# A change to a kernel

A Trainium2 kernel in raw Bass. Each change is traced through the code before it is run; then its result is given, and at the end why.

## The inputs

From the reference program:

~~~python
D_MODEL = 1024
BATCH = 1
SEQ = 512
DEPTH = 2
ATT_HEADS = 8
ATT_KV_HEADS = 2
HEAD_DIM = 64
IDX_HEADS = 8
IDX_DIM = 64
TOPK_MAX = 256
Q_BLOCK = 128
ROPE_THETA = 10000.0
RWKV_HEADS = 4
RWKV_HEAD = 64
RWKV_DECAY_LORA = 32
RWKV_A_LORA = 32
RWKV_MV_LORA = 32
RWKV_GATE_LORA = 64
RWKV_GN_EPS = 64e-5
GDN_HEADS = 4
GDN_HEAD = 64
GDN_CONV = 4
GDN_CHUNK = 64
D_FF = 2816
NORM_EPS = 1e-6
ATT_W = ATT_HEADS * HEAD_DIM
KV_W = ATT_KV_HEADS * HEAD_DIM
RWKV_W = RWKV_HEADS * RWKV_HEAD
GDN_W = GDN_HEADS * GDN_HEAD
MIX_W = ATT_W + RWKV_W + GDN_W
ATT_SPLITS = (ATT_W, KV_W, KV_W, IDX_HEADS * IDX_DIM, IDX_DIM, IDX_HEADS)
RWKV_SPLITS = (RWKV_W, RWKV_W, RWKV_W, RWKV_DECAY_LORA, RWKV_A_LORA, RWKV_GATE_LORA)
GDN_SPLITS = (GDN_W, GDN_W, GDN_W, GDN_W, GDN_HEADS, GDN_HEADS)
RWKV_IN = sum(RWKV_SPLITS)
GROUP_SPLITS = (sum(ATT_SPLITS), RWKV_IN, sum(GDN_SPLITS))
IN_W = sum(GROUP_SPLITS)
DEPTH_2 = 1
MEM_LEN = 256
EPS = 1e-6
FOX_HEADS = 8
FOX_HEAD_DIM = 64
TOP_K = 2
def setup_inputs(seed=0):
    out = dict(first_inputs(seed))
    for name, value in second_inputs(seed + 1).items():
        if name != "x":
            out[name + "_2"] = value
    return out
def setup_inputs(seed=0):
    import zlib
    import numpy as np
    out = dict(_drawn_inputs(seed))
    spreads = {}
    factors = {'att_q_norm': 7.054,
     'att_k_norm': 7.094,
     'rwkv_a0': 3.278,
     'rwkv_gn_w': 5.221,
     'rwkv_gn_b': 4.617,
     'rwkv_v0': 8.0,
     'rwkv_v_down': 7.445,
     'rwkv_v_up': 5.538,
     'gdn_o_norm': 4.659,
     'mem_norm_2': 8.0,
     'mix_norm_2': 4.607,
     'b_forget_2': 3.298,
     'w_alpha_up_2': 2.831,
     'b_alpha_2': 6.7,
     'fox_out_gain_2': 7.544,
     'gla_out_gain_2': 8.0,
     'cross_norm_2': 8.0,
     'moe_norm_2': 4.241,
     'b_router_group_2': 6.172,
     'b_router_expert_2': 28.024,
     'final_norm_2': 8.051}
    for name, (base, spread) in spreads.items():
        noise = np.random.default_rng([zlib.crc32(name.encode()), seed]).standard_normal(out[name].shape)
        drawn = base * np.exp(spread * noise) if base else spread * noise
        out[name] = jnp.asarray(drawn.astype(out[name].dtype))
    for name, factor in factors.items():
        out[name] = (out[name] * factor).astype(out[name].dtype)
    return out
~~~

## The kernel

This version passes the check below. Parts that the changes do not touch are left out, as marked.

~~~python
from contextlib import ExitStack
import concourse.bass as bass
from concourse import mybir
F32 = mybir.dt.float32
F32R = mybir.dt.float32r
U32 = mybir.dt.uint32
I32 = mybir.dt.int32
ALU = mybir.AluOpType
ACT = mybir.ActivationFunctionType
AX = mybir.AxisListType.X
P = 128
DEPTH, D, SEQ, D_FF = 2, 1024, 512, 2816
KC = D // P
NT = SEQ // P
# ... lines 15 to 26 left out
W_BUFS, LOOK, E_RING = 4, 3, 6
# ... lines 28 to 49 left out
    out, at = {}, 0
# ... lines 51 to 54 left out
CONST, NCONST = _columns([
    ("ident", P), ("ones", P), ("bones", P), ("rope", NT * 2 * HD), ("cmask", 4 * P), ("upper", P), ("lower", P),
    ("slower", P), ("supper", P), ("lev", 7 * P), ("levT", 7 * P), ("rank4", 4),
# ... lines 58 to 69 left out
    def step(self, *names):
        self.count += 1
        for name in names:
            assert name not in self.found, name
            self.found[name] = self.count
        return self.sem, 1
    def at(self, *name):
        return self.sem, 1 if self.value is None else self.value[name]
# ... lines 78 to 82 left out
    def wait_ge(self, *a, **k):
        return self
# ... lines 85 to 104 left out
def sweep(ap, n):
    return ap.unsqueeze(1).to_broadcast([P, n, ap.shape[-1]])
def two(ap):
    return ap.rearrange("p (c t) -> p c t", c=2)
def flat(ap):
    return ap.rearrange("p c t -> p (c t)")
# ... lines 111 to 118 left out
def build(nc, x_in, mem_in, const_in, w1_in, w2_in, y_out):
    with ExitStack() as ctx:
# ... lines 121 to 137 left out
        bank = [ctx.enter_context(nc.psum_tensor(f"bank{n}", [P, 512], F32)) for n in range(8)]
# ... lines 139 to 153 left out
        col = sb("col", 320)
# ... lines 155 to 169 left out
        def C(name, n=None):
            a, w = CONST[name]
            return const[:, a:a + w] if n is None else const[:, a + n * P:a + (n + 1) * P]
# ... lines 173 to 186 left out
        ident, ones, bones = C("ident"), C("ones"), C("bones")
# ... lines 188 to 206 left out
        for at, n, who in ((0, 17, pe), (17, 4, dve), (21, 2, dve), (23, 2, dve), (25, 1, pe)):
# ... lines 208 to 292 left out
        def mean_pe(e, tag, out):
            e.wait_ge(*pool.at("sum", tag, KC - 2))
            e.wait_ge(*act.at("square", tag, KC - 1))
            for t in range(NT):
                for n, part in enumerate((SUM, LAST)):
                    made = e.matmul(out[:, t:t + 1], part[:, t * P:(t + 1) * P], ones[:, 0:1], start=n == 0, stop=n == 1)
# ... lines 299 to 312 left out
        def norm_pe(e, tag, before=None):
            if before is not None:
                first = norm_order[tag][0]
                e.wait_ge(*dve.at("res", *before, first))
                for _ in range(2):
                    e.matmul(bank[first][:, :], ones, C("cmask"), start=True, stop=True)
# ... lines 319 to 474 left out
        def ffn_steps(key):
            for part, pairs in enumerate(FFN_PARTS):
                k, kd = part_slots(key, part)
                for i in range(3 * pairs):
                    gate = i // 2 if i < 2 * pairs and i % 2 else None
                    up = i // 2 - 1 if i and i <= 2 * pairs and i % 2 == 0 else None
                    more = k + i + 1 if i < 3 * pairs - 1 else part_slots(key, 1)[0] if part == 0 else None
                    yield (key, part), k, i, more, gate, up, i == 3 * pairs - 1
        def ffn_act(e, key, more_after):
            for unit, k, i, more, gate, up, end in ffn_steps(key):
                if more is None:
                    more = more_after
                if more is not None:
                    split_act(e, more)
# ... lines 489 to 495 left out
        def ffn_dve(e, key, more_after, nxt=None, gains=None):
            for unit, k, i, more, gate, up, end in ffn_steps(key):
# ... lines 498 to 500 left out
                if more is None:
                    more = more_after
                if more is not None:
                    split_dve(e, more)
# ... lines 505 to 538 left out
        def out_act(e, tag, k, count, more, done, ahead=0, begun=0):
# ... lines 540 to 549 left out
            if more is not None:
                split_act(e, more)
        def out_dve(e, tag, k, count, more, order, ahead=0, key=None, gains=None, ready=None, begun=0):
# ... lines 553 to 558 left out
            if more is not None:
                split_dve(e, more)
# ... lines 561 to 723 left out
        def inverse_dve(e, tag, R, B, part):
            for lv in range(1, 7):
                yield
                yield
                for i in range(2):
# ... lines 729 to 731 left out
                    e.copy_predicated(dst, sweep(C(mask, lv), 4).bitcast(U32), heads4(B[i][:, :])).then_inc(
# ... lines 733 to 737 left out
        def identities_pool(e, tag, R, part, ready):
            for wait in ready:
                e.wait_ge(*wait)
            for i in range(2):
                e.tensor_copy(R.T[:, i], sweep(ident, 4)).then_inc(*pool.step())
                e.tensor_copy(R.Tt[:, 2 * part + i], sweep(ident, 4)).then_inc(
# ... lines 744 to 882 left out
        def rwkv_room(l, A, S):
# ... lines 884 to 895 left out
            spilled = flat(xT)
            R.e_pos, R.e_neg, R.e_prev = (spilled[:, n * 2 * SEQ:(n + 1) * 2 * SEQ] for n in range(3))
            R.At, R.Bt, R.Kt, R.Rt = R.e_prev, flat(R.a_), R.e_neg, R.e_pos
            R.v_tok, R.b_tok, R.k_tok = (flat(x).rearrange("p (t n) -> p t n", t=NT) for x in (R.r_, R.k_, R.kk))
            free = flat(R.v_)
# ... lines 901 to 917 left out
        def masked(e, dst, b, mask, *name):
            for half in range(2):
                e.tensor_tensor(dst[:, 2 * half:2 * half + 2, :], pair(b[half]), sweep(mask, 2), ALU.mult).then_inc(
                    *dve.step(*([name] if half else [])))
        def first_level(e, dst, b, mask, *name):
            for half in range(2):
                e.copy_predicated(dst[:, 2 * half:2 * half + 2, :], sweep(mask, 2).bitcast(U32), pair(b[half])).then_inc(
# ... lines 925 to 927 left out
        def rwkv_pe(e, R):
# ... lines 929 to 966 left out
            for n, src in enumerate((flat(R.v_), R.Bt, R.Kt)):
# ... lines 968 to 1053 left out
        def rwkv_act(e, R):
# ... lines 1055 to 1088 left out
            e.activation(R.e_prev, R.e_prev, ACT.Exp).then_inc(*act.step(("e_prev", l)))
            e.activation(R.e_pos, R.cm, ACT.Exp).then_inc(*act.step(("e_pos", l)))
            e.activation(R.e_neg, R.cm, ACT.Exp, scale=-1.0).then_inc(*act.step(("e_neg", l)))
            e.activation(R.mid, R.mid, ACT.Exp).then_inc(*act.step(("mid", l)))
            e.activation(R.end, tiles(R.cm)[:, :, P - 1], ACT.Exp).then_inc(*act.step(("end", l)))
# ... lines 1094 to 1127 left out
        def rwkv_dve(e, R):
# ... lines 1129 to 1172 left out
            ldf = flat(R.ld)
            for n in range(8):
                e.tensor_tensor_scan(R.cm[:, n * P:(n + 1) * P], ones, ldf[:, n * P:(n + 1) * P], 0.0, ALU.mult,
# ... lines 1176 to 1185 left out
            af, kf, kkf, rf = flat(R.a_), flat(R.k_), flat(R.kk), flat(R.r_)
# ... lines 1187 to 1208 left out
            for part in range(2):
                for i in range(2):
# ... lines 1211 to 1214 left out
                    first_level(e, R.T[:, i], B, C("lev", 0), "T0", l, q)
                    yield
                    e.wait_ge(*pe.at("BA", l, q))
                    first_level(e, R.Tt[:, q], B, C("levT", 0), "start", tag, q)
# ... lines 1219 to 1221 left out
            for q in range(NT):
                for n, (mask, dst) in enumerate((("supper", R.AK), ("upper", R.RB), ("upper", R.RK))):
# ... lines 1224 to 1226 left out
                    masked(e, dst, B, C(mask), ("AK", "RB", "RK")[n], l, q)
# ... lines 1228 to 1269 left out
        def delta_room(l, A, S):
# ... lines 1271 to 1278 left out
            stat = col[:, 0:256].rearrange("p (n t h) -> p n t h", n=16, h=4)
            R.beta, R.g, R.gcum, R.egc, R.w_, R.x_, R.y4, R.nb, R.nbe, R.gl = (stat[:, n] for n in range(10))
            R.ea, R.stat = col[:, 256:260], col[:, 260:276]
            spilled = flat(xT)
            R.k_tok = spilled[:, 6 * SEQ:8 * SEQ].rearrange("p (t n) -> p t n", t=NT)
            R.vb = flat(R.v_).rearrange("p (t n) -> p t n", t=NT)
            projected = flat(xn)
# ... lines 1286 to 1295 left out
        def delta_pe(e, R):
            l, B, W = R.l, R.B, R.W
            tag = ("delta", l)
            qf, kf, vf = flat(R.q_), flat(R.k_), flat(R.v_)
# ... lines 1300 to 1308 left out
            e.matmul(B[0][:, 0:16], C("upper"), R.g, start=True, stop=True)
            e.matmul(B[0][:, 16:32], ones, R.g, start=True, stop=True).then_inc(*pe.step(("gc", l)))
# ... lines 1311 to 1324 left out
            for part in range(2):
                for i in range(2):
# ... lines 1327 to 1334 left out
                    for h in range(4):
                        made = e.matmul(R.D4[:, h * P:(h + 1) * P], R.g[:, q, h:h + 1].to_broadcast([P, P]), C("upper"),
# ... lines 1337 to 1360 left out
            for c in range(2):
                e.wait_ge(*dve.at("T", tag, 6, NT - 1))
                for q in range(NT):
                    for half in range(2):
                        h = 2 * half + c
                        made = e.matmul(B[c][half_of(half), q * P:(q + 1) * P],
                                        R.g[:, q, h:h + 1].to_broadcast([P, HD]), C("upper"), start=True, stop=True)
# ... lines 1368 to 1414 left out
        def delta_act(e, R):
# ... lines 1416 to 1430 left out
            e.activation(R.x_, R.x_, ACT.Exp).then_inc(*act.step())
            own(e, act)
            e.activation(R.x_, R.x_, ACT.Ln, bias=1.0).then_inc(*act.step())
            e.activation(R.ea, par1("a_log"), ACT.Exp).then_inc(*act.step(("softplus", l)))
# ... lines 1435 to 1437 left out
            e.activation(R.egc, R.gcum, ACT.Exp).then_inc(*act.step())
            e.activation(R.x_, R.x_, ACT.Exp).then_inc(*act.step())
            e.activation(R.gl, R.gl, ACT.Exp).then_inc(*act.step(("gl", l)))
# ... lines 1441 to 1450 left out
            for part in range(2):
                for i in range(2):
                    q = 2 * part + i
                    e.wait_ge(*dve.at("dec", l, q))
                    e.activation(R.dec, R.dec, ACT.Exp, scale=-1.0).then_inc(*act.step(("dec", l, q)))
# ... lines 1456 to 1466 left out
            for c in range(2):
                e.wait_ge(*pe.at("q_decay", l, c))
                e.activation(W[c], B[c][:, :], ACT.Exp).then_inc(*act.step(("q_decay", l, c)))
# ... lines 1470 to 1485 left out
        def delta_dve(e, R):
# ... lines 1487 to 1502 left out
            e.tensor_tensor(R.g, R.small[:, :, 12:16], sweep(par1("dt_bias"), NT), ALU.add).then_inc(*dve.step())
# ... lines 1504 to 1514 left out
            e.scalar_tensor_tensor(out=R.g, in0=R.w_, scalar=-1.0, in1=sweep(R.ea, NT), op0=ALU.mult,
# ... lines 1516 to 1519 left out
            e.tensor_copy(flat(R.gcum), B[0][:, 0:16]).then_inc(*dve.step())
            e.tensor_copy(flat(R.gl), B[0][:, 16:32]).then_inc(*dve.step())
# ... lines 1522 to 1539 left out
            for part in range(2):
                for i in range(2):
# ... lines 1542 to 1552 left out
                    e.tensor_tensor(R.dec, R.dec, sweep(C("lower"), 4), ALU.mult).then_inc(*dve.step())
# ... lines 1554 to 1570 left out
                    e.copy_predicated(R.T[:, i], sweep(C("lev", 0), 4).bitcast(U32), R.low).then_inc(*dve.step())
                    e.wait_ge(*act.at("Lt", l, q))
                    e.copy_predicated(R.Tt[:, q], sweep(C("levT", 0), 4).bitcast(U32), R.Lt[:, i]).then_inc(
# ... lines 1574 to 1617 left out
        def attention_room(l, A):
# ... lines 1619 to 1630 left out
            S.work = [S.late[:, 0:20 * HD], flat(mixed[:, 0:4, :])[:, 0:20 * HD]]
# ... lines 1632 to 1634 left out
            S.rope = C("rope").rearrange("p (t n) -> p t n", t=NT)
# ... lines 1636 to 1719 left out
        def attention_act(e, M, blocks, first, scale):
            tag, n = M.tag, len(blocks)
            for i in range(n + 2):
# ... lines 1723 to 1727 left out
                if i < n:
# ... lines 1729 to 1732 left out
                    if b.mask is None:
                        if g >= 2:
                            e.wait_ge(*pe.at("turn", tag, g - 2))
                        e.activation(p_row, M.SCORES[:, :b.width], ACT.Exp, bias=nm, scale=scale if b.scale is None else b.scale,
                                     accum_out=sm).then_inc(*act.step(("exp", tag, g), ("read", tag, g)))
                    else:
                        e.activation(p_row, p_row, ACT.Exp, bias=nm, scale=scale, accum_out=sm).then_inc(
# ... lines 1740 to 1801 left out
        def dsa_act(e, S):
# ... lines 1803 to 1813 left out
            e.activation(flat(S.stat), flat(S.stat), ACT.Sqrt, bias=eps[:, 0:1], scale=1.0 / HD).then_inc(
# ... lines 1815 to 1852 left out
        def dsa_pool(e, S):
            l = S.l
            for t in range(NT):
# ... lines 1856 to 1862 left out
                e.tensor_tensor(w3[:, :, 0:32], S.heads[:, t, :, 32:64], sweep(sin[:, 0:32], 20), ALU.mult).then_inc(
                    *pool.step())
                e.tensor_tensor(w3[:, :, 32:64], S.heads[:, t, :, 0:32], sweep(sin[:, 32:64], 20), ALU.mult).then_inc(
# ... lines 1866 to 1869 left out
        def dsa_dve(e, S):
# ... lines 1871 to 1877 left out
            e.reciprocal(flat(S.stat), flat(S.stat)).then_inc(*dve.step())
# ... lines 1879 to 1886 left out
            for t in range(NT):
# ... lines 1888 to 1893 left out
                e.tensor_tensor(S.o3, S.heads[:, t], sweep(S.rope[:, t, 0:HD], 20), ALU.mult).then_inc(*dve.step())
# ... lines 1895 to 1902 left out
            for q in range(NT):
                w = P * (q + 1)
                mask = C("cmask")[:, 4 * P - w:4 * P]
                keep, score, spare = S.keeps[q % 2][:, 0:w], S.score[:, :w], S.spare[:, :w]
                if q > 0:
# ... lines 1908 to 1931 left out
                    e.tensor_scalar(keep, score, S.thr, None, ALU.is_gt).then_inc(*dve.step())
# ... lines 1933 to 1939 left out
                    e.tensor_tensor_scan(spare, ones[:, 0:1].to_broadcast([P, w]), score, 0.0, ALU.mult,
# ... lines 1941 to 1978 left out
        def gla_room(F):
# ... lines 1980 to 1991 left out
            G.end, G.stat = col[:, 0:8], col2[:, 24:28]
# ... lines 1993 to 2085 left out
        def second_dve(e, F, G, N):
# ... lines 2087 to 2090 left out
            for n in range(4):
                e.wait_ge(*act.at("in2", G_GLA + n))
                e.tensor_scalar(G.gate[:, n, :], G.gate[:, n, :], par2("gla_gain")[:, n:n + 1], None, ALU.mult).then_inc(
                    *dve.step(*([("gates",)] if n == 3 else [])))
# ... lines 2095 to 2097 left out
        def tile_unit_pe(e, tag, q, wrk, heads, sums, stat, b, free):
# ... lines 2099 to 2102 left out
            for c in range(4):
                made = e.matmul(sums[:, n * c:n * c + n], wrk[:, c * P:(c + 1) * P], bones[:, 0:P:HD] if n == 2 else
                                ones[:, 0:1], start=True, stop=True)
# ... lines 2106 to 2142 left out
        def log_sigmoid_act(e, tag, s1):
            e.wait_ge(*dve.at("minus_abs", tag))
            e.activation(s1, s1, ACT.Exp).then_inc(*act.step())
            own(e, act)
            e.activation(s1, s1, ACT.Ln, bias=1.0).then_inc(*act.step(("log", tag)))
        def fox_blocks(F):
            blocks = []
            for q in range(NT):
                w = P * (q + 1)
                for h in range(8):
                    part = slice(HD * (h % 2), HD * (h % 2) + HD)
                    blocks.append(Block(
                        w, [(F.q_[part, h // 2, q * P:(q + 1) * P], F.k_[part, h // 2, 0:w]),
                            (ident[:, h:h + 1].to_broadcast([P, P]), F.cf[:, 0:w])],
                        C("cmask")[:, 4 * P - w:4 * P], lambda s, c=h // 2: F.v[:, s, c * P:(c + 1) * P], part,
# ... lines 2158 to 2187 left out
        def fox_dve(e, F):
# ... lines 2189 to 2192 left out
            e.tensor_tensor_scan(s1, ones[0:8, 0:1].to_broadcast([8, SEQ]), cf, 0.0, ALU.mult, ALU.add).then_inc(
# ... lines 2194 to 2279 left out
        def gla_act(e, G):
# ... lines 2281 to 2285 left out
            e.activation(G.ek, G.ek, ACT.Exp).then_inc(*act.step())
            e.activation(G.end, G.end, ACT.Exp).then_inc(*act.step(("to_end",)))
# ... lines 2288 to 2295 left out
            for lv in range(7):
                late, early = split_view(G.eq, lv)[:, :, 1, :], split_view(G.ek, lv)[:, :, 0, :]
                e.wait_ge(*dve.at("gap", lv, 0))
                e.activation(late, late, ACT.Exp).then_inc(*act.step(("gap", lv, 0)))
                e.wait_ge(*dve.at("gap", lv, 1))
                e.activation(early, early, ACT.Exp).then_inc(*act.step(("gap", lv, 1)))
# ... lines 2302 to 2305 left out
            e.activation(G.eq, G.cs, ACT.Exp).then_inc(*act.step(("q_decay",)))
# ... lines 2307 to 2316 left out
        def gla_dve(e, G):
# ... lines 2318 to 2326 left out
            for n in range(8):
                e.tensor_tensor_scan(cs[:, n * P:(n + 1) * P], ones, la[:, n * P:(n + 1) * P], 0.0, ALU.mult,
# ... lines 2329 to 2343 left out
            for q in range(NT):
                for half in range(2):
                    dst, src = pair_of(q, half)
                    e.wait_ge(*pe.at("pair", -1, q, half))
                    e.tensor_tensor(dst, src, sweep(ident, 2), ALU.mult).then_inc(*dve.step(("pair", -1, q, half)))
# ... lines 2349 to 2352 left out
            for lv in range(7):
# ... lines 2354 to 2371 left out
                mask = sweep(C("levT", lv), 2).bitcast(U32)
# ... lines 2373 to 2406 left out
        def memory_pe(e):
            for c in range(KC):
                e.wait_ge(*act.at("mem_sq", c))
                e.matmul(bank[4][:, :MEM], ones, tmp[2][:, c % 2 * MEM:(c % 2 + 1) * MEM], start=c == 0,
# ... lines 2411 to 2437 left out
                                           in1=rstd, op0=ALU.mult, op1=ALU.mult).then_inc(
                        *dve.step(*([("mem_normed",)] if c == KC - 1 else [])))
                yield
        def cross_room(F):
            X, A = Room(), Arena(4 * SLOT)
            X.k_, X.v = F.k_mem, F.v_mem
            X.q_ = A.take(4 * SEQ).rearrange("p (c t) -> p c t", c=4)
            X.plus, X.minus = col2[:, 100:104], col2[:, 104:108]
            X.attend = [softmax_room(("cross", n), A, banks, at) for n, banks, at in (
                (0, bank[5:8], 0), (1, bank[1:4], 8))]
            return X
        def cross_blocks(X, n):
            blocks = []
            for q in range(NT):
                for h in (n, n + 2):
                    b = Block(
                        MEM, [(X.q_[:, h, q * P:(q + 1) * P], X.k_[:, h, :])], None,
                        lambda s, h=h: X.v[:, s, h * P:(h + 1) * P], slice(0, P), mixed[:, h, q * P:(q + 1) * P])
                    b.scale, b.minus = X.plus[:, q:q + 1], X.minus[:, q:q + 1]
                    blocks.append(b)
            return blocks
        def cross_pe(e, X):
            gate_first_pe(e, "cross", XQ_AT, 0)
            gate_up_pe(e, XQ_AT + 1, 2, None)
            weave(*((1, attention_pe(e, X.attend[n], cross_blocks(X, n), 0, [act.at("cross_q", 3)])) for n in range(2)))
        def later(split, e, k):
            for _ in range(8):
                yield
            split(e, k)
        def cross_act(e, X):
            rows_act_in(e, "cross", par2("cross_norm"), [
                [dve.at("res", "mix2_out", 0, c)] + ([pe.at("down", ("mix2_out", 0), 7)] if c >= 6 else [])
                for c in range(KC)])
            split_act(e, XQ_AT + 1)
            root_act(e, "cross", side_of("cross"))
            for n in range(4):
                e.wait_ge(*pe.at("used", XQ_AT + n // 2))
                e.activation(X.q_[:, n, :], bank[n][:, :], ACT.Copy).then_inc(*act.step(("cross_q", n)))
                if n == 1:
                    split_act(e, XO_AT)
            weave(*((1, attention_act(e, X.attend[n], cross_blocks(X, n), 0, P ** -0.5)) for n in range(2)),
                  (1, later(split_act, e, XO_AT + 1)))
        def cross_dve(e, X):
            split_dve(e, XQ_AT + 1)
            root_dve(e, "cross")
            own(e, dve)
            e.tensor_scalar(X.plus, rstd_col, P ** -0.5, None, ALU.mult).then_inc(*dve.step())
            e.tensor_scalar(X.minus, rstd_col, -P ** -0.5, None, ALU.mult).then_inc(*dve.step())
            split_dve(e, XO_AT)
            weave(*((1, attention_dve(e, X.attend[n], cross_blocks(X, n), 0, P ** -0.5)) for n in range(2)),
                  (1, later(split_dve, e, XO_AT + 1)))
        ids_row, ids_slot = ids[:, 0:8], ids[:, 8:15]
        token_rows = flat(mixed).rearrange("p (t d) -> p t d", t=NT)
        picked = tmp[0][:, 0:128].rearrange("p (k t n) -> p k t n", k=2, t=NT)
        chosen = tmp[1][:, 0:64].rearrange("p (t n) -> p t n", t=NT)
        gate_of = col2[:, 0:8].rearrange("p (k t) -> p k t", k=2)
        moe_rows = [xn[:, (c + 4) % KC, :] for c in range(KC)]
        turned_banks = [1, 2, 3, 4, 5, 6]
        lev_at = CONST["lev"][0]
        x_tok = [C("rope"), C("cmask"), const[:, lev_at:lev_at + 512], const[:, lev_at + 512:lev_at + 1024],
                 v_first[:, 0:512], v_first[:, 512:1024], tmp[2][:, :], tmp[3][:, :]]
        def turned_bank(t, half):
            return bank[turned_banks[(2 * t + half) % len(turned_banks)]]
        def router_pe(e):
            k = ROUTER_AT
            w = columns(k)
            e.wait_ge(*there(k))
            for i, c in enumerate(norm_order["moe"]):
                e.wait_ge(*act.at("moe_row", c))
                if i == KC - 1:
                    mean_pe(e, "moe", bank[7])
                for t in range(NT):
                    made = e.matmul(bank[0][:, 20 * t:20 * t + 20], moe_rows[c][:, t * P:(t + 1) * P], w[:, c, 0:20],
                                    start=i == 0 and t == 0, stop=i == KC - 1 and t == NT - 1)
            made.then_inc(*pe.step(("logits",), ("slot", k)))
            for t in range(NT):
                for half in range(2):
                    b, before = turned_bank(t, half), 2 * t + half - len(turned_banks)
                    if before >= 0:
                        e.wait_ge(*act.at("token_rows", before // 2, before % 2))
# ... lines 2518 to 2523 stand in the diff
                            act.at("x_tok", before - 2 * NT)))
# ... lines 2525 to 2539 stand in the diff
                if c >= 6:
                    e.wait_ge(*pe.at("down", ("cross_out", 0), KC - 1))
                e.activation(moe_rows[c], xT[:, c, :], ACT.Copy, scale=par2("moe_norm")[:, c:c + 1]).then_inc(
                    *act.step(("moe_row", c)))
                square_act(e, "moe", i, None)
            root_act(e, "moe", bank[7])
            for t in range(NT):
                for half in range(2):
                    e.wait_ge(*pe.at("token_rows", t, half))
                    if t == 0 and half == 0:
# ... lines 2550 to 2563 stand in the diff
            e.wait_ge(*pe.at("logits"))
            own(e, dve)
            e.tensor_tensor(logits, bank[0][:, 0:80].rearrange("p (t n) -> p t n", t=NT), wide(rstd_col, [P, NT, 20]),
                            ALU.mult).then_inc(*dve.step())
            own(e, dve)
            e.tensor_tensor(logits, logits, sweep(par2("b_router"), NT), ALU.add).then_inc(*dve.step())
            ex, oh, es, o1, o2, w_ = (col[:, 96 + 16 * n:112 + 16 * n].rearrange("p (t n) -> p t n", t=NT)
                                      for n in range(6))
            mx, pg, p1, p2 = (col[:, 80 + 4 * n:84 + 4 * n] for n in range(4))
            big = col[:, 192:256].rearrange("p (t e n) -> p t e n", t=NT, e=4)
            rank = sweep(C("rank4"), NT)
            def over(ap):
                return wide(ap, [P, NT, 4])
            def first_of(dst, src, top):
                own(e, dve)
                e.tensor_tensor(dst, src, over(top), ALU.is_equal).then_inc(*dve.step())
                own(e, dve)
                e.tensor_tensor(dst, dst, rank, ALU.mult).then_inc(*dve.step())
                own(e, dve)
                e.tensor_reduce(mx, dst, AX, ALU.max).then_inc(*dve.step())
                own(e, dve)
                e.tensor_tensor(dst, dst, over(mx), ALU.is_equal).then_inc(*dve.step())
            own(e, dve)
            e.tensor_reduce(pg, logits[:, :, 0:4], AX, ALU.max).then_inc(*dve.step())
            first_of(oh, logits[:, :, 0:4], pg)
            own(e, dve)
            e.tensor_tensor(big, logits[:, :, 4:20].rearrange("p t (g n) -> p t n g", g=4),
                            oh.unsqueeze(2).to_broadcast([P, NT, 4, 4]), ALU.mult).then_inc(*dve.step())
            own(e, dve)
            e.tensor_reduce(flat(es), big.rearrange("p t e n -> p (t e) n"), AX, ALU.add).then_inc(*dve.step())
            own(e, dve)
            e.tensor_reduce(p1, es, AX, ALU.max).then_inc(*dve.step())
            first_of(o1, es, p1)
            own(e, dve)
            e.scalar_tensor_tensor(out=w_, in0=o1, scalar=NEG, in1=es, op0=ALU.mult, op1=ALU.add).then_inc(*dve.step())
            own(e, dve)
            e.tensor_reduce(p2, w_, AX, ALU.max).then_inc(*dve.step())
            first_of(o2, w_, p2)
            own(e, dve)
            for k, one in enumerate((o1, o2)):
                e.tensor_tensor(picked[:, k].rearrange("p t (g n) -> p t g n", g=4),
                                oh.unsqueeze(3).to_broadcast([P, NT, 4, 4]),
                                one.unsqueeze(2).to_broadcast([P, NT, 4, 4]), ALU.mult).then_inc(*dve.step())
            own(e, dve)
            e.tensor_tensor(chosen, picked[:, 0], picked[:, 1], ALU.add).then_inc(*dve.step(("chosen",)))
            e.tensor_tensor(ex, logits[:, :, 0:4], over(pg), ALU.subtract).then_inc(*dve.step())
            e.tensor_tensor(col[:, 112:116], p2, p1, ALU.subtract).then_inc(*dve.step(("gaps",)))
# ... lines 2611 to 2620 stand in the diff
            own(e, dve)
            e.tensor_tensor(base, ends, more, ALU.subtract).then_inc(*dve.step())
            own(e, dve)
# ... lines 2624 to 2630 stand in the diff
            own(e, dve)
            e.tensor_tensor(place, place, ranks, ALU.add).then_inc(*dve.step())
            own(e, dve)
            e.scalar_tensor_tensor(out=place, in0=sweep(C("expert"), NT), scalar=float(P), in1=place, op0=ALU.mult,
                                   op1=ALU.add).then_inc(*dve.step())
            own(e, dve)
            for k in range(2):
                e.tensor_tensor(picked[:, k], picked[:, k], place, ALU.mult).then_inc(*dve.step())
            own(e, dve)
            e.tensor_reduce(col[:, 264:272], picked.rearrange("p k t n -> p (k t) n"), AX, ALU.add).then_inc(*dve.step())
            own(e, dve)
            e.tensor_copy(ids_row, col[:, 264:272]).then_inc(*dve.step(("rows",)))
            seven = col[:, 192:192 + MORE * 16].rearrange("p (j n) -> p j n", j=MORE)
            own(e, dve)
            e.tensor_tensor(seven, sweep(ends, MORE), wide(C("expert")[:, 0:MORE], [P, MORE, 16]), ALU.is_le).then_inc(
                *dve.step())
            own(e, dve)
            e.tensor_reduce(col2[:, 64:71], seven, AX, ALU.add).then_inc(*dve.step())
            own(e, dve)
            e.tensor_scalar(col2[:, 64:71], col2[:, 64:71], float(N_EXPERTS - 1), 6.0, ALU.min, ALU.mult).then_inc(
                *dve.step())
            own(e, dve)
            e.tensor_scalar(col2[:, 64:71], col2[:, 64:71], float(EXPERT_AT), None, ALU.add).then_inc(*dve.step())
            own(e, dve)
            e.tensor_copy(ids_slot, col2[:, 64:71]).then_inc(*dve.step(("slots",)))
            for n in range(LOOK):
                split_expert_dve(e, n)
            second = col[:, 112:116]
            e.wait_ge(*act.at("gates"))
            e.tensor_reduce(mx, ex, AX, ALU.add).then_inc(*dve.step())
            e.tensor_scalar(p1, second, 1.0, None, ALU.add).then_inc(*dve.step())
            own(e, dve)
            e.tensor_tensor(mx, mx, p1, ALU.mult).then_inc(*dve.step())
            own(e, dve)
            e.reciprocal(gate_of[:, 0], mx).then_inc(*dve.step())
            own(e, dve)
            e.tensor_tensor(gate_of[:, 1], gate_of[:, 0], second, ALU.mult).then_inc(*dve.step())
        flat_xn, flat_mixed = flat(xn), flat(mixed)
        rows_in, rows_out = ([flat_xn[:, (2 * m + n) * D:(2 * m + n + 1) * D] for n in range(2)] for m in range(2))
        row_hi, row_lo = ([over(f"row_{n}{i}", mixed_at + 4 * (2 * m + i) * D, D) for i in range(2)]
                          for m, n in enumerate(("hi", "lo")))
        e_hi, e_lo = ([over(f"e_{n}{i}", arena_at + 4 * (W_BUFS * m + i) * SLOT, SLOT) for i in range(W_BUFS)]
                      for m, n in enumerate(("hi", "lo")))
        spare_at = 2 * W_BUFS * SLOT
        e_ring = [arena[:, spare_at + n * SLOT:spare_at + (n + 1) * SLOT] for n in range(E_RING - RING)] + [
            ring[:, k % RING, :] for k in range(len(sources) - RING, len(sources))]
        turn_at = spare_at + (E_RING - RING) * SLOT
        h_hi2, h_lo2 = ([over(f"h_{n}{i}", arena_at + 4 * (turn_at + (2 * m + i) * 512), 512) for i in range(2)]
                        for m, n in enumerate(("turned_hi", "turned_lo")))
        h_full = [arena[:, turn_at + (4 + n) * 512:turn_at + (5 + n) * 512] for n in range(2)]
        assert turn_at + 6 * 512 <= ARENA
        GATE, UP, TURNED_H, Y, ROWS = bank[0], bank[1], bank[2], bank[3:5], bank[5:7]
        pieces = [(0, s) for s in range(4)]
        for b in range(1, BLOCKS):
            pieces += [(b, s) for s in range(4)] + [(b - 1, 4), (b - 1, 5)]
        pieces += [(BLOCKS - 1, 4), (BLOCKS - 1, 5)]
        place_of = {piece: m for m, piece in enumerate(pieces)}
        def low_done(m):
            return (pool if pieces[m][1] == 5 else dve).at("expert_lo", m)
        def split_expert_act(e, m):
            e.wait_ge(expert_landed[m % E_RING], 16 * (m // E_RING + 1))
            if m >= W_BUFS:
                e.wait_ge(*pe.at("expert_used", m - W_BUFS))
            e.activation(e_hi[m % W_BUFS][:, :], e_ring[m % E_RING], ACT.Copy).then_inc(*act.step(("expert_hi", m)))
        def split_expert_dve(e, m):
            if pieces[m][1] != 5:
                e.wait_ge(*act.at("expert_hi", m))
                e.tensor_tensor(e_lo[m % W_BUFS][:, :], e_ring[m % E_RING], e_hi[m % W_BUFS][:, :].bitcast(F32),
                                ALU.subtract).then_inc(*dve.step(("expert_lo", m)))
        def split_expert_pool(e, m):
            e.wait_ge(*act.at("expert_hi", m))
            e.tensor_tensor(e_lo[m % W_BUFS][:, :], e_ring[m % E_RING], e_hi[m % W_BUFS][:, :].bitcast(F32),
                            ALU.subtract).then_inc(*pool.step(("expert_lo", m)))
        def piece_pe(e, m, left, out, start, stop):
            e.wait_ge(*low_done(m))
            for k in range(2):
                for part, w in ((0, e_hi), (0, e_lo), (1, e_hi)):
                    for half in range(2):
                        made = e.matmul(out[half][:, :], left[part](k),
                                        w[m % W_BUFS][:, k * D + half * 512:k * D + half * 512 + 512],
                                        start=start and k == 0 and part == 0 and w is e_hi,
                                        stop=stop and k == 1 and part == 1)
# ... lines 2713 to 2718 stand in the diff
                made = e.transpose(ROWS[c // 4][:, c % 4 * P:(c % 4 + 1) * P], rows_in[b % 2][:, c * P:(c + 1) * P],
                                   ident)
                if c % 4 == 3:
                    made.then_inc(*pe.step(("row_turn", b, c // 4)))
        def turn_h_pe(e, b):
            e.wait_ge(*dve.at("expert_h", b))
            if b:
                e.wait_ge(*dve.at("h_lo", b - 1))
            for f in range(4):
                made = e.transpose(TURNED_H[:, f * P:(f + 1) * P], h_full[b % 2][:, f * P:(f + 1) * P], ident)
            made.then_inc(*pe.step(("h_turn", b)))
        def down_expert_pe(e, b, s):
            if s == 4:
                e.wait_ge(*dve.at("h_lo", b))
                if b:
                    e.wait_ge(*act.at("expert_y", b - 1))
                    e.wait_ge(*dve.at("expert_y", b - 1))
            piece_pe(e, place_of[b, s], [lambda k, x=x: x[b % 2][:, (2 * (s - 4) + k) * P:(2 * (s - 4) + k + 1) * P]
                                         for x in (h_hi2, h_lo2)], Y, s == 4, s == 5)
        def experts_pe(e):
            turn_rows_pe(e, 0)
            for b in range(BLOCKS):
                for s in range(4):
                    if s == 0:
                        e.wait_ge(*dve.at("row_lo", b, 1))
                        if b:
                            e.wait_ge(*dve.at("expert_h", b - 1))
                    piece_pe(e, place_of[b, s], [lambda k, x=x: x[b % 2][:, (2 * s + k) * P:(2 * s + k + 1) * P]
                                                 for x in (row_hi, row_lo)], (GATE, UP), s == 0, s == 3)
                    if s == 1 and b:
                        turn_h_pe(e, b - 1)
                if b + 1 < BLOCKS:
                    turn_rows_pe(e, b + 1)
                if b:
                    for s in (4, 5):
                        down_expert_pe(e, b - 1, s)
            turn_h_pe(e, BLOCKS - 1)
            for s in (4, 5):
                down_expert_pe(e, BLOCKS - 1, s)
        def rows_act(e, b):
            for half in range(2):
                e.wait_ge(*pe.at("row_turn", b, half))
                if b >= 2:
                    e.wait_ge(*pe.at("expert_used", place_of[b - 2, 3]))
                e.activation(row_hi[b % 2][:, 512 * half:512 * half + 512], ROWS[half][:, :], ACT.Copy).then_inc(
                    *act.step(("row_hi", b, half)))
        def rows_dve(e, b):
            for half in range(2):
                part = slice(512 * half, 512 * half + 512)
                e.wait_ge(*act.at("row_hi", b, half))
                e.tensor_tensor(row_lo[b % 2][:, part], ROWS[half][:, :], row_hi[b % 2][:, part].bitcast(F32),
                                ALU.subtract).then_inc(*dve.step(("row_lo", b, half)))
        def turned_h_act(e, b):
            e.wait_ge(*pe.at("h_turn", b))
            if b >= 2:
                e.wait_ge(*pe.at("expert_used", place_of[b - 2, 5]))
            e.activation(h_hi2[b % 2][:, :], TURNED_H[:, :], ACT.Copy).then_inc(*act.step(("h_hi", b)))
        def turned_h_dve(e, b):
            e.wait_ge(*act.at("h_hi", b))
            e.tensor_tensor(h_lo2[b % 2][:, :], TURNED_H[:, :], h_hi2[b % 2][:, :].bitcast(F32), ALU.subtract).then_inc(
                *dve.step(("h_lo", b)))
        def silu_act(e, b):
            e.wait_ge(*pe.at("expert_used", place_of[b, 3]))
            if b >= 2:
                e.wait_ge(*pe.at("h_turn", b - 2))
            e.activation(h_full[b % 2], GATE[:, :], ACT.Silu).then_inc(*act.step(("expert_silu", b)))
        def silu_dve(e, b):
            e.wait_ge(*act.at("expert_silu", b))
            e.tensor_tensor(h_full[b % 2], h_full[b % 2], UP[:, :], ALU.mult).then_inc(*dve.step(("expert_h", b)))
        def out_rows(e, b):
            e.wait_ge(*pe.at("expert_used", place_of[b, 5]))
            if b >= 2:
                e.wait_ge(rows_stored[b % 2], 16 * (b // 2))
        def experts_act(e):
            rows_act(e, 0)
            for m, (b, s) in enumerate(pieces):
                if m + LOOK < len(pieces):
                    split_expert_act(e, m + LOOK)
                if s == 1 and b:
                    turned_h_act(e, b - 1)
# ... lines 2799 to 2807 left out
        def experts_dve(e):
            rows_dve(e, 0)
            for m, (b, s) in enumerate(pieces):
                if m + LOOK < len(pieces):
                    split_expert_dve(e, m + LOOK)
# ... lines 2813 to 2845 left out
        def experts_sync(e):
# ... lines 2847 to 2858 left out
            for m, (b, s) in enumerate(pieces):
# ... lines 2860 to 2879 left out
                while stored < BLOCKS and m >= place_of[stored, 5] + E_RING + LOOK:
# ... lines 2881 to 2909 left out
        def end_dve(e):
            for s in range(NT + 2):
                if s < NT:
                    first, second = back[s]
                    e.wait_ge(rows_back[s], 32)
                    for half in range(2):
                        cols = slice(512 * half, 512 * half + 512)
                        e.scalar_tensor_tensor(out=first[:, cols], in0=first[:, cols], scalar=gate_of[:, 0, s:s + 1],
                                               in1=x_tok[2 * s + half], op0=ALU.mult, op1=ALU.add).then_inc(*dve.step())
# ... lines 2919 to 2937 left out
        R, D_, S, N = [], [], [], []
# ... lines 2939 to 3068 left out
def layout(inputs):
# ... lines 3070 to 3079 left out
        out, at = [], 0
# ... lines 3081 to 3157 left out
    both = np.stack([gate, up], 4).transpose(0, 1, 3, 2, 4, 5).reshape(N_EXPERTS, 4, P, SLOT)
# ... lines 3159 to 3168 left out
    const = np.concatenate([np.eye(P), np.ones((P, P)), (r // HD) == (s // HD), rope, cmask, r <= s, r >= s, r > s,
# ... lines 3170 to 3187 left out
~~~

## The check

Each version is built for the chip and then run in the instruction-level simulator with its race detector on. The run must end, and the outputs must be finite and agree with the reference within bounds. A version can fail by a data race, a semaphore race, a deadlock, NaN or inf, wrong values, a read of memory that it has not written, or a refusal by the build. The simulator fills memory that was never written with NaN and refuses most reads of bytes that still belong to an earlier tile.

## Change 1, to the kernel above

~~~diff
--- before.py
+++ after.py
@@ -2518,6 +2518,14 @@
                     for n in range(4):
                         made = e.transpose(b[:, n * P:(n + 1) * P], moe_rows[4 * half + n][:, t * P:(t + 1) * P], ident)
                     made.then_inc(*pe.step(("token_rows", t, half)))
+            e.wait_ge(*dve.at("chosen"))
+            e.matmul(bank[7][:, 0:64], C("supper"), flat(chosen), start=True, stop=False)
+            for t in range(NT - 1):
+                e.matmul(bank[7][:, 16 * (t + 1):64], ones, sweep(chosen[:, t, :], NT - 1 - t), start=False,
+                         stop=t == NT - 2)
+            for t in range(NT):
+                made = e.matmul(bank[0][:, 0:16], ones, chosen[:, t, :], start=t == 0, stop=t == NT - 1)
+            made.then_inc(*pe.step(("ranks",)))
             for n in range(2 * NT):
                 b, before = turned_bank(NT, n), 2 * NT + n - len(turned_banks)
                 e.wait_ge(*(act.at("token_rows", before // 2, before % 2) if before < 2 * NT else
@@ -2525,15 +2533,6 @@
                 for m in range(4):
                     made = e.transpose(b[:, m * P:(m + 1) * P], xT[:, 4 * (n % 2) + m, n // 2 * P:(n // 2 + 1) * P], ident)
                 made.then_inc(*pe.step(("x_tok", n)))
-            e.wait_ge(*dve.at("chosen"))
-            e.wait_ge(*act.at("x_tok", 2 * NT - 1))
-            e.matmul(bank[3][:, 0:64], C("supper"), flat(chosen), start=True, stop=False)
-            for t in range(NT - 1):
-                e.matmul(bank[3][:, 16 * (t + 1):64], ones, sweep(chosen[:, t, :], NT - 1 - t), start=False,
-                         stop=t == NT - 2)
-            for t in range(NT):
-                made = e.matmul(bank[4][:, 0:16], ones, chosen[:, t, :], start=t == 0, stop=t == NT - 1)
-            made.then_inc(*pe.step(("ranks",)))
         def router_act(e):
             for i, c in enumerate(norm_order["moe"]):
                 e.wait_ge(*dve.at("res", "cross_out", 0, c))
@@ -2550,14 +2549,14 @@
                         e.wait_ge(*dve.at("rstd", "moe"))
                     e.activation(token_rows[:, t, 512 * half:512 * half + 512], turned_bank(t, half)[:, :], ACT.Copy,
                                  scale=rstd_col[:, t:t + 1]).then_inc(*act.step(("token_rows", t, half)))
+            for n in range(LOOK):
+                split_expert_act(e, n)
+            e.wait_ge(*dve.at("gaps"))
+            e.activation(col[:, 96:116], col[:, 96:116], ACT.Exp).then_inc(*act.step(("gates",)))
             e.wait_ge(rows_zeroed, 16 * BLOCKS)
             for n in range(2 * NT):
                 e.wait_ge(*pe.at("x_tok", n))
                 e.activation(x_tok[n], turned_bank(NT, n)[:, :], ACT.Copy).then_inc(*act.step(("x_tok", n)))
-            for n in range(LOOK):
-                split_expert_act(e, n)
-            e.wait_ge(*dve.at("gaps"))
-            e.activation(col[:, 96:116], col[:, 96:116], ACT.Exp).then_inc(*act.step(("gates",)))
         def router_dve(e):
             root_dve(e, "moe")
             logits = col[:, 0:80].rearrange("p (t n) -> p t n", t=NT)
@@ -2611,10 +2610,10 @@
             more, ends, base = (col2[:, 16 + 16 * n:32 + 16 * n] for n in range(3))
             place = col[:, 192:256].rearrange("p (t n) -> p t n", t=NT)
             e.wait_ge(*pe.at("ranks"))
-            e.tensor_scalar(more, bank[4][:, 0:16], P + 0.5, None, ALU.is_gt).then_inc(*dve.step())
+            e.tensor_scalar(more, bank[0][:, 0:16], P + 0.5, None, ALU.is_gt).then_inc(*dve.step())
             for n in (2, 3):
                 own(e, dve)
-                e.scalar_tensor_tensor(out=more, in0=bank[4][:, 0:16], scalar=n * P + 0.5, in1=more, op0=ALU.is_gt,
+                e.scalar_tensor_tensor(out=more, in0=bank[0][:, 0:16], scalar=n * P + 0.5, in1=more, op0=ALU.is_gt,
                                        op1=ALU.add).then_inc(*dve.step())
             own(e, dve)
             e.tensor_tensor_scan(ends, ones[:, 0:16], more, 0.0, ALU.mult, ALU.add).then_inc(*dve.step())
@@ -2624,7 +2623,7 @@
             e.tensor_tensor(base, base, C("expert"), ALU.subtract).then_inc(*dve.step())
             own(e, dve)
             e.tensor_scalar(base, base, float(P), float(P * (N_EXPERTS - 1)), ALU.mult, ALU.add).then_inc(*dve.step())
-            ranks = bank[3][:, 0:64].rearrange("p (t n) -> p t n", t=NT)
+            ranks = bank[7][:, 0:64].rearrange("p (t n) -> p t n", t=NT)
             e.tensor_scalar(place, ranks, P - 0.5, None, ALU.is_gt).then_inc(*dve.step())
             own(e, dve)
             e.tensor_tensor(place, place, sweep(base, NT), ALU.mult).then_inc(*dve.step())
@@ -2713,6 +2712,8 @@
             made.then_inc(*pe.step(("expert_used", m)))
         def turn_rows_pe(e, b):
             e.wait_ge(rows_landed[b % 2], 16 * (b // 2 + 1))
+            if b == 0:
+                e.wait_ge(*act.at("x_tok", 2 * NT - 1))
             for c in range(KC):
                 if b and c % 4 == 0:
                     e.wait_ge(*dve.at("row_lo", b - 1, c // 4))
~~~

### Trace

1. Hunks in order.
   - Hunk 1 (`router_pe`): the rank matmuls now sit between the `token_rows` transposes and the `x_tok` transposes. They write `bank[7][:, 0:64]` and `bank[0][:, 0:16]`, wait on `chosen` and step `ranks`.
   - Hunk 2: the old block on `bank[3]` and `bank[4]` goes, and with it the PE wait on `act.at("x_tok", 2 * NT - 1)`.
   - Hunk 3 (`router_act`): `split_expert_act` for n = 0, 1, 2 and the `gates` Exp move ahead of the `rows_zeroed` wait and the eight `x_tok` copies.
   - Hunks 4 and 5 (`router_dve`): the count reads move to `bank[0]`, and `ranks` moves to `bank[7]`.
   - Hunk 6 (`turn_rows_pe`): at b = 0 there is a new wait on `x_tok` 7.

2. Bank 7. Its earlier content is the mean: `mean_pe(e, "moe", bank[7])` writes columns 0 to 3, and `root_act(e, "moe", bank[7])` consumes them. Can the rank matmul overwrite those sums before they are read? The matmul waits on `dve.at("chosen")`. DVE reaches `chosen` only after `root_dve(e, "moe")`, and the logits multiply reads `rstd_col`, which derives from those sums. The body of `root_act` is left out, but `rstd` cannot be produced before the sums are consumed. The chain is read of bank 7, `rstd`, logits, `chosen`, PE write. The overwrite is ordered.

3. Bank 0. The logits occupy `bank[0][:, 0:80]`. DVE reads them in its first multiply, many steps ahead of `chosen`, with `own(e, dve)` waits between. The count matmul writes columns 0 to 15 after `chosen`, so that read is finished. No other printed reader of the logits touches PSUM; later ones use `col[:, 0:80]`.

4. Accumulation flags. In bank 7, `start=True` covers 0:64, then t = 0 adds to 16:64, t = 1 to 32:64 and t = 2 to 48:64, with stop on t = 2. The sweep counts are 3, 2 and 1, giving 48, 32 and 16 columns, which match. In bank 0, t = 0 starts and t = 3 stops. The Trainium skill's PSUM page says a start clears the bits of the whole bank for the quadrants written. No other group is open: the logits group stopped at the last c and t, and each mean group closed with its second part. The two rank groups lie in different banks.

5. When are banks 0 and 7 reused? `GATE` is `bank[0]`. Its first write is `piece_pe` at b = 0, s = 0, behind `dve.at("row_lo", 0, 1)`. That step comes from `rows_dve` in the experts stage, after the rank reads on DVE's strict FIFO, where the later semaphore value also covers them. Bank 7 is not among `GATE, UP, TURNED_H, Y, ROWS`, which use 0, 1, 2, 3:5 and 5:7. Neither new home is reclaimed early.

6. `x_tok` bank rotation. `turned_bank(4, n)` uses index (8 + n) mod 6, giving banks 3, 4, 5, 6, 1, 2, 3, 4 for n = 0 to 7. For n = 0, `before` is 2, so PE waits on `token_rows` (1, 0). For n = 5 it is 7, so (3, 1). For n = 6 and 7 it is 8 and 9, so `x_tok` 0 and 1. The last holders of banks 3 and 4 match. The old ranks in banks 3 and 4 needed `x_tok` 7; the new banks are outside the rotation, so the removed wait is not needed for the matmuls.

7. What else did the removed wait protect? `turn_rows_pe(e, 0)` transposes into `ROWS`, banks 5 and 6, which ACT reads at `x_tok` 2 and 3. Hunk 6 puts the wait on `x_tok` 7 there, before the first transpose. `UP` is bank 1 (read at n = 4), `TURNED_H` bank 2 (n = 5) and `Y` banks 3 and 4 (n = 6, 7). All are first written later on PE than this wait. Closed by `e.wait_ge(*act.at("x_tok", 2 * NT - 1))`.

8. Do the `x_tok` copies destroy a matmul operand? Their targets are rope, cmask, 1024 columns from `lev`, `v_first`, `tmp[2]` and `tmp[3]`. `lev` is 896 wide, so the first 128 columns of `levT` go too. `supper`, `ones`, `ident` and `rank4` lie outside that range. `chosen` is `tmp[1]` and `picked` is `tmp[0]`. Intact.

9. The moved ACT work. `gates` needs `gaps` from DVE. Its range `col[:, 96:116]` holds `ex` and the gap columns. After `gaps`, DVE works in `col2`, `col[:, 192:304]` and `ids`, and touches 96:116 only after `act.at("gates")`. The `oh` columns at 112:116 were last read before the `chosen` wait. No overlap.

10. The early `split_expert_act` for n = 0, 1, 2 writes `e_hi[0..2]` in the arena. The PE `token_rows` waits stand before it, and matmuls complete in program order, so earlier PE readers such as the cross stage are done; DVE has passed `rstd`. It no longer stands behind `rows_zeroed`. Could the zero source be in the arena? The memset and those DMAs are left out. In the printed code the wait directly guards the `x_tok` writes, which still follow it. This rests on unseen lines and stays a small risk.

11. Is there a wait cycle? ACT: `token_rows`, `expert_landed`, `gaps`, then `x_tok`. DVE: `logits`, `chosen`, `gaps`, `ranks`, `rows`, `slots`, `expert_hi` 0 to 2, `gates`. PE: `token_rows`, `chosen`, `ranks`, `x_tok`, then `rows_landed`. `gaps` needs neither `ranks` nor ACT beyond the root. Beyond what stands before it on PE, `ranks` needs only `chosen`. `x_tok` 6 needs ACT's `x_tok` 0, which needs PE's `x_tok` 0, issued earlier. A cycle would need the loads of expert pieces 0 to 2 to wait on `x_tok`. The opening of `experts_sync` is left out; pieces 0 to 2 all belong to block 0. The printed waits have no cycle.

12. Buffers of the row scatter and gather. `rows_in` lies over `xn`, whose `moe_rows` feed the `token_rows` transposes. `ranks` still follows those on PE, so `rows`, which follows `ranks`, still implies they finished. The `x_tok` transposes read `xT` and now run after `ranks`. A printed overwrite of `xT` in that window does not appear; the DMA lines are left out. Expert processing on PE cannot start until `x_tok` 7.

13. Weighing: the riskiest new access is the rank matmul into `bank[7]` and `bank[0]`, closed by `e.wait_ge(*dve.at("chosen"))`. The removed wait reappears before `ROWS` is written. Residual doubt lies in unseen DMA lines: the zero source, and what the expert loads and the `xT` reuse wait for. The forecast is a pass.

Verdict before the run: it passes the check (chance of passing: 84 in 100).

### Result

The version passed the check. It also gave the right result on a Trainium2 chip.

## Why change 1 passed

A near version failed with a data race:

~~~text
PsumBankConflict: PSUM bank conflict (core 0): PE WRITE(bank5) and the earlier Activation READ(bank5) both use PSUM bank 5, partitions 0-31, and nothing orders them: the earlier instruction is Activation instruction #1533 and engine PE is only synchronized with Activation instructions through #1532.
Prior Instruction I-21837 : ACT Activation wait:S[matmuls_done]>=1419 out=[dt.float32@const_set+1920:[[3732, 128], [1, 512]]] in=[dt.float32@bank5_set:[[512, 128], [1, 512]], 0, 1, 0] func=ActivationFunctionType.Copy  update:S[activations_done]++1
[cut]
~~~

From that version to this one:

~~~diff
--- before.py
+++ after.py
@@ -2713,4 +2713,6 @@
         def turn_rows_pe(e, b):
             e.wait_ge(rows_landed[b % 2], 16 * (b // 2 + 1))
+            if b == 0:
+                e.wait_ge(*act.at("x_tok", 2 * NT - 1))
             for c in range(KC):
                 if b and c % 4 == 0:
~~~

The weak point was dropping `e.wait_ge(*act.at("x_tok", 2 * NT - 1))` from ahead of the rank matmuls. The matmuls no longer need it, since `bank[0]` and `bank[7]` are outside the rotation. It also stood before `turn_rows_pe(e, 0)`, whose `ROWS` are `bank[5:7]`.

Through `turned_bank(NT, n)` the `x_tok` copies read banks 3, 4, 5, 6, 1, 2, 3, 4. The transposes for n = 6 and 7 make PE wait only for copies 0 and 1. The line added under `if b == 0:` orders PE behind copy 7, which ACT, a strict FIFO, finishes last.

The near version differs only in lacking that wait and its `if`. Its message names an ACT read of `bank5` into `const_set+1920`. The printed column widths put `lev` at 1920, so this is `x_tok` copy 2. PE is synchronized through #1532, likely copy 1, and the read is #1533. The PE write is likely the first row transpose into `ROWS[0]`. `rows_landed` did not cover the read.

The rule comes from the message: PE and ACT may not use one bank's partitions unordered. The Trainium skill's PSUM page agrees, calling such an overlap a `PSUM_COLLISION`. In the earlier passing kernel the removed wait gave this order.

The trace in hindsight. The forecast was right. Step 7 decided it: it tied the removed wait to banks 5 and 6 at copies 2 and 3 and found the new wait before the first transpose.

Step 9 is false in "After `gaps`, DVE works in `col2`, `col[:, 192:304]` and `ids`": DVE also multiplies `picked` in `tmp[0]` and writes `e_lo` through `split_expert_dve` before `gates`. Neither touches 96:116, so its conclusion holds.

Steps 10, 11 and 12 leaned on left-out DMA lines. The pass settles, for the version run, the doubts about the zero source, a wait cycle and the `xT` reuse in the simulator; the right result on the chip is separate evidence.

To carry over. When a block moves to other PSUM banks and takes its wait away, list every later PE write that the wait also ordered behind ACT's reads, and check that each still has a wait covering the last read of its bank.
